# A change to a kernel

A Trainium2 kernel in raw Bass. Each change is traced through the code before it is run; then its result is given, and at the end why.

## The inputs

From the reference program:

~~~python
D_MODEL = 1024
BATCH = 1
SEQ = 512
DEPTH = 1
PLE_DIM = 256
ATTN_HEADS = 8
ATTN_HEAD_DIM = 64
ATTN_WIDTH = ATTN_HEADS * ATTN_HEAD_DIM
Q_BLOCK = 128
CONV_WIDTH = ATTN_WIDTH
CONV_K = 3
N_BRANCH = 2
PEER_HEADS = 8
PEER_NKEYS = 128
PEER_N_EXPERTS = PEER_NKEYS * PEER_NKEYS
PEER_QDIM = 256
PEER_HALF = PEER_QDIM // 2
PEER_TOPK = 16
TOKEN_CHUNK = 128
EPS = 1e-6
IN_SIZES = [ATTN_WIDTH, ATTN_WIDTH, ATTN_WIDTH, ATTN_HEADS,
            CONV_WIDTH, CONV_WIDTH, CONV_WIDTH, D_MODEL, D_MODEL]
IN_TOTAL = sum(IN_SIZES)
IN_SPLITS = np.cumsum(IN_SIZES)[:-1].tolist()
kernel_name = "fox_shortconv_peer_hybrid"
_drawn_inputs = setup_inputs
def setup_inputs(seed: int = 0) -> dict:
    key = jax.random.key(seed)
    ks = jax.random.split(key, 20)
    D = D_MODEL
    f32 = jnp.float32
    nrm = lambda k, shape, s: jax.random.normal(k, shape, f32) * s
    return {
        "x": nrm(ks[0], (BATCH, SEQ, D), 1.0),
        "p": nrm(ks[1], (DEPTH, BATCH, SEQ, PLE_DIM), 1.0),
        "g_mix": 1.0 + nrm(ks[2], (DEPTH, D), 0.02),
        "w_in": nrm(ks[3], (DEPTH, D, IN_TOTAL), D ** -0.5),
        "b_f": jax.random.uniform(ks[4], (DEPTH, ATTN_HEADS), f32, 1.0, 6.0),
        "conv_w": nrm(ks[5], (DEPTH, CONV_K, CONV_WIDTH), CONV_K ** -0.5),
        "w_branch": nrm(ks[6], (DEPTH, N_BRANCH, ATTN_WIDTH, D), ATTN_WIDTH ** -0.5),
        "w_out": nrm(ks[7], (DEPTH, D, D), D ** -0.5),
        "g_ffn": 1.0 + nrm(ks[8], (DEPTH, D), 0.02),
        "w_peer_q": nrm(ks[9], (DEPTH, D, PEER_HEADS, PEER_QDIM), D ** -0.5),
        "peer_k1": nrm(ks[10], (DEPTH, PEER_HEADS, PEER_NKEYS, PEER_HALF), PEER_HALF ** -0.5),
        "peer_k2": nrm(ks[11], (DEPTH, PEER_HEADS, PEER_NKEYS, PEER_HALF), PEER_HALF ** -0.5),
        "peer_u": nrm(ks[12], (DEPTH, PEER_N_EXPERTS, D), D ** -0.5),
        "peer_v": nrm(ks[13], (DEPTH, PEER_N_EXPERTS, D), PEER_HEADS ** -0.5),
        "g_ple": 1.0 + nrm(ks[14], (DEPTH, D), 0.02),
        "w_ple_gate": nrm(ks[15], (DEPTH, D, D), D ** -0.5),
        "w_ple_proj": nrm(ks[16], (DEPTH, PLE_DIM, D), PLE_DIM ** -0.5),
        "g_final": 1.0 + nrm(ks[17], (D,), 0.02),
    }
def setup_inputs(seed=0):
    import zlib
    import numpy as np
    out = dict(_drawn_inputs(seed))
    spreads = {}
    factors = {'g_ple': 42.925, 'g_final': 8.249}
    for name, (base, spread) in spreads.items():
        noise = np.random.default_rng([zlib.crc32(name.encode()), seed]).standard_normal(out[name].shape)
        drawn = base * np.exp(spread * noise) if base else spread * noise
        out[name] = __import__('jax').numpy.asarray(drawn.astype(out[name].dtype))
    for name, factor in factors.items():
        out[name] = (out[name] * factor).astype(out[name].dtype)
    return out
~~~

## The kernel

This version passes the check below. Parts that the changes do not touch are left out, as marked.

~~~python
from contextlib import ExitStack
import concourse.bass as bass
from concourse import mybir
F32 = mybir.dt.float32
F32R = mybir.dt.float32r
BF16 = mybir.dt.bfloat16
U32 = mybir.dt.uint32
ALU = mybir.AluOpType
ACT = mybir.ActivationFunctionType
AX = mybir.AxisListType
P = 128
T = 512
TT = T // P
D = 1024
DC = D // P
HEADS = 8
PAIRS = HEADS // 2
HD = 64
CW = 512
CC = CW // P
TAPS = 3
PH = 8
NK = 128
TOPK = 16
HK = PH * TOPK
EPS = 1e-6
MASKED = -3.0e38
UW = 1024
U_V = 0
U_MIX = U_V + 4
N_MIX = 5 * PAIRS
U_MERGE = U_MIX + N_MIX
N_MERGE = 3 * DC
U_OUT = U_MERGE + N_MERGE
U_PQ = U_OUT + DC
N_PQ = 2 * PH
U_DENSE = U_PQ + N_PQ
GB = 8
GROUPS = NK // GB
EARLY = GROUPS - 1
DENSE = T - P
IN_BUFS = 8
IN_LAG = 4
LEAD = 4
LOW_LAG = 1
POOL_U = 5
PACE = 3.95
TAIL_U = 18
LAST = 4
RING = 8
TILE_ORDER = (1, 2, 3, 0)
BATCH = 16
BATCHES = HK // BATCH
ROWS = 8
ROW_LAG = 5
U_V0 = U_DENSE + NK
U_PLE = U_DENSE + 2 * NK
U_GATE = U_PLE + 3
N_UNITS = U_GATE + DC
END_ORDER = (1, 2, 0, 3)
RAW = 4
SL = 8
MIX = ["q", "k"]
for _i in range(PAIRS):
    MIX += ["C", "x"] + (["q", "k"] if _i < PAIRS - 1 else []) + ["B"]
PAIR_CHUNKS = [36, 36, 40, 32]
AHEAD = 6
def pair_share(pair, s):
    start, n = sum(PAIR_CHUNKS[:pair]), PAIR_CHUNKS[pair]
    ahead = AHEAD if pair == 0 else 0
    def before(s):
        return start if s == 0 else start + ahead + (n - ahead) * s // (2 * TT)
    return range(before(s), before(s + 1))
GT = 32
CH = T // GT
ZERO = 1024
ZEROS = NK * DENSE // ZERO
HEAD_ORDER = [(0, 0), (0, 1), (0, 2), (0, 3), (1, 0), (0, 4), (1, 1), (0, 5), (1, 2), (0, 6)]
HEAD_ORDER += [(2, 0), (1, 3), (0, 7), (2, 1), (1, 4), (2, 2), (1, 5), (2, 3), (1, 6), (2, 4), (1, 7), (2, 5), (2, 6), (2, 7)]
def pace(i):
    return 6 + (i * 4 // 13 if i < 160 else 49 + (i - 160) * 2 // 7)
def picks_at(step):
    return [k for k in range(HK) if (k // 2 if k < BATCH else BATCH // 2 + (k - BATCH) * 7 // 8) == step]
def rows_at(step):
    return [k for k in range(HK) if BATCH // 2 + k * 7 // 8 == step]
def batch_at(step):
    return [b for b in range(BATCHES) if BATCH // 2 + 3 + BATCH * 7 // 8 * b == step]
def low_by_dve(n):
    return n >= U_DENSE + POOL_U + SL
def lows_before(n, by_dve):
    return sum(low_by_dve(k) == by_dve for k in range(n))
EXP_AT = (3, 16, 32, 48)
def peer_block_kernel(nc, xT, pT, stream, w_f, b_f, conv_w, gains, keysT, gate_dram, gelu_dram, outT):
    ctx = ExitStack()
    with ctx:
        def sb(name, shape, dt, where=ctx):
            return where.enter_context(nc.sbuf_tensor(name, shape, dt))
        score_dram = nc.dram_tensor("score_dram", (NK, P, T), F32, kind="Internal").ap()
        gates = nc.dram_tensor("gates", (P, NK, DENSE), F32, kind="Internal").ap()
        def sem(name):
            return ctx.enter_context(nc.semaphore(name))
        x = sb("x", [P, DC, T], F32)
        tokens = ExitStack()
        hh = sb("hh", [P, DC, T], F32R, tokens)
        hl = sb("hl", [P, DC, T], F32R, tokens)
# ... lines 106 to 108 left out
        wh = sb("wh", [P, SL, UW], F32R)
        wl = sb("wl", [P, SL, UW], F32R)
        ones = sb("ones", [P, P], F32)
        mean_w = sb("mean_w", [P, 1], F32)
        eps = sb("eps", [P, 1], F32)
        factor = sb("factor", [P, TT], F32)
# ... lines 115 to 117 left out
        gain = sb("gain", [P, 4, DC], F32)
# ... lines 119 to 121 left out
        sq = sb("sq", [P, 2, T], F32, mix)
        hf = sb("hf", [P, 2, T], F32, mix)
# ... lines 124 to 128 left out
        v_sb = sb("v_sb", [P, TT, CW], F32, att)
# ... lines 130 to 138 left out
        wf = sb("wf", [P, DC, HEADS], F32, att)
        wf_h = sb("wf_h", [P, DC, HEADS], F32R, att)
        wf_l = sb("wf_l", [P, DC, HEADS], F32R, att)
# ... lines 142 to 172 left out
        spare = sb("spare", [P, 2 * TT + 1], F32)
# ... lines 174 to 214 left out
        pairs = [ctx.enter_context(nc.psum_tensor(f"pair{b}", [P, D], F32)) for b in range(4)]
        psum = [pairs[b // 2][:, b % 2 * T:(b % 2 + 1) * T] for b in range(8)]
        x_in = [sem(f"x_in{i}") for i in range(4)]
        const_in = sem("const_in")
        keys_in = sem("keys_in")
        raw_in = [sem(f"raw_in{i}") for i in range(RAW)]
        hi_done = sem("hi_done")
        lo_done = sem("lo_done")
        unit_used = sem("unit_used")
        consts = sem("consts")
        consts2 = sem("consts2")
        sq_ready = sem("sq_ready")
        sq_used = sem("sq_used")
        sum_ready = sem("sum_ready")
        std_ready = sem("std_ready")
        diag_ready = sem("diag_ready")
        row_ready = sem("row_ready")
        hf_ready = sem("hf_ready")
        hh_ready = sem("hh_ready")
        h_ready = sem("h_ready")
        v_out = sem("v_out")
        f_ready = sem("f_ready")
        f_out = sem("f_out")
        f_turned = sem("f_turned")
        f_abs = sem("f_abs")
        f_exp = sem("f_exp")
        f_ln = sem("f_ln")
        logf_ready = sem("logf_ready")
        cum_ready = sem("cum_ready")
        cum_out = sem("cum_out")
        aug_in = [sem(f"aug_in{i}") for i in range(2)]
        mix_act = sem("mix_act")
        mix_dve = sem("mix_dve")
# ... lines 248 to 309 left out
        wf_split = sem("wf_split")
# ... lines 311 to 316 left out
        def by_act(m):
            return sum(k in "qkC" for k in MIX[:m])
        def by_dve(m):
            return sum(k in "xB" for k in MIX[:m])
        def wait_mix_out(eng, m):
            if MIX[m] in "qkC":
                eng.wait_ge(mix_act, by_act(m) + 1)
            else:
                eng.wait_ge(mix_dve, by_dve(m) + 1)
        def wait_low(eng, n):
            if low_by_dve(n):
                eng.wait_ge(low_own, lows_before(n + 1, True))
            else:
                eng.wait_ge(lo_done, lows_before(n + 1, False))
        @block.sync
        def _(sp):
            for i in range(4):
                sp.dma_start(x[:, 2 * i:2 * i + 2, :], xT[2 * i:2 * i + 2].rearrange("c p t -> p c t")).then_inc(x_in[i], 16)
            def load_block(b):
                if b >= IN_BUFS:
                    sp.wait_ge(w_done, b - IN_BUFS + 1)
                elif b == 0:
                    for r in range(TT - 1):
                        sp.wait_ge(scattered[r], 16 * HK)
                sp.wait_ge(score_kept[b % 4], 16 * (b // 4 + 1))
                sp.dma_start(score_in[:, b % IN_BUFS, :], score_dram[b, :, P:]).then_inc(score_back[b % IN_BUFS], 16)
                sp.dma_start(gate[:, b % IN_BUFS, :], gates[:, b, :]).then_inc(gate_in[b % IN_BUFS], 16)
            gates_flat = gates.rearrange("b a t -> b (a t)")
            def clear_gates(i):
                if i == 0:
                    sp.wait_ge(zero_set, 1)
                sp.dma_start(gates_flat[:, ZERO * i:ZERO * (i + 1)], zeros[:]).then_inc(zero_out, 16)
            for n in range(N_UNITS):
                m = n - U_V0
                for i in range(ZEROS):
                    if U_PQ + 9 + i // 2 == n:
                        clear_gates(i)
                if 0 <= m - IN_LAG < NK:
                    load_block(m - IN_LAG)
                if n >= RAW:
                    wait_low(sp, n - RAW)
                if n == U_PLE:
                    sp.dma_start(raw[:, n % RAW, :].rearrange("p (k t) -> p k t", k=2), pT).then_inc(raw_in[n % RAW], 16)
                elif U_PLE < n < U_GATE:
                    sp.dma_start(raw[:, n % RAW, :], stream[U_PLE + 5 * (n - U_PLE - 1)]).then_inc(raw_in[n % RAW], 16)
                elif n >= U_GATE:
                    half, kk = divmod(n - U_GATE, 4)
                    first = U_PLE + 5 * half + 1
                    part = stream[first:first + 4, :, 2 * P * kk:2 * P * (kk + 1)]
                    sp.dma_start(raw[:, n % RAW, :].rearrange("p (j w) -> p j w", j=4),
                                 part.rearrange("j p w -> p j w")).then_inc(raw_in[n % RAW], 16)
                else:
                    sp.dma_start(raw[:, n % RAW, :], stream[n]).then_inc(raw_in[n % RAW], 16)
            for i, tile in enumerate(END_ORDER):
                for half in range(2):
                    k = 2 * i + half
                    sp.wait_ge(out_ready, k + 1)
                    sp.dma_start(outT[4 * half:4 * (half + 1), :, tile * P:(tile + 1) * P].rearrange("c p t -> p c t"),
                                 outb[:, k % 4, :].rearrange("p (c t) -> p c t", c=4)).then_inc(stored[k % 4], 16)
            for i in range(4):
                sp.wait_ge(stored[i], 32)
        @block.gpsimd
        def _(pool):
            nc.gpsimd.memset(mean_w[:], 1.0 / D).then_inc(consts, 1)
            nc.gpsimd.memset(ones[:], 1.0).then_inc(consts, 1)
            nc.gpsimd.memset(eps[:], EPS).then_inc(consts, 1)
            nc.gpsimd.memset(ident[:], 0.0).then_inc(consts, 1)
            nc.gpsimd.memset(tri[:], 1.0).then_inc(consts, 1)
            nc.gpsimd.memset(mask[:], 0.0).then_inc(consts, 1)
            pool.wait_ge(consts, 6)
            nc.gpsimd.affine_select(out=ident[:], in_=ident[:], compare_op=ALU.not_equal, fill=1.0, base=0,
                                    pattern=[[-1, P]], channel_multiplier=1).then_inc(consts2, 1)
# ... lines 389 to 392 left out
            nc.gpsimd.iota(iota_nk[:], pattern=[[1, NK]], base=0, channel_multiplier=0,
                           allow_small_or_imprecise_dtypes=True).then_inc(consts2, 1)
            nc.gpsimd.iota(iota_k[:], pattern=[[1, TOPK]], base=0, channel_multiplier=0,
                           allow_small_or_imprecise_dtypes=True).then_inc(consts2, 1)
            nc.gpsimd.iota(token[:], pattern=[[P, TT]], base=0, channel_multiplier=1,
                           allow_small_or_imprecise_dtypes=True).then_inc(consts2, 1)
            def low(n):
                if low_by_dve(n):
                    return
                pool.wait_ge(hi_done, n + 1)
                nc.gpsimd.tensor_tensor(wl[:, n % SL, :], raw[:, n % RAW, :], wh[:, n % SL, :].bitcast(F32),
                                        ALU.subtract).then_inc(lo_done, 1)
            gate_list = gates.rearrange("b a t -> (b a t)").unsqueeze(1)
            def scatter(i):
# ... lines 407 to 413 left out
                if i == 0 or pace(i) > pace(i - 1):
                    pool.wait_ge(unit_used, U_DENSE + pace(i))
                k = TOPK * h + i % TOPK
                nc.gpsimd.indirect_dma_start(gate_list, bass.IndirectOffsetOnAxis(ap=gate_at[:, r, k:k + 1], axis=0),
                                             gate_val[:, r, k:k + 1], None).then_inc(scattered[r], 16)
            for n in range(U_PQ + SL):
                low(n)
            pool.wait_ge(unit_used, U_PQ)
            nc.gpsimd.memset(zeros[:], 0.0).then_inc(zero_set, 1)
            for n in range(U_PQ + SL, U_DENSE + SL):
# ... lines 424 to 430 left out
            def pick(k):
                nc.gpsimd.indirect_dma_start(picked[:, k:k + 1], None, score_list,
                                             bass.IndirectOffsetOnAxis(ap=score_at[:, k:k + 1], axis=0)).then_inc(picks_in[k // BATCH], 16)
            def fetch_row(k):
                if k >= ROWS:
                    pool.wait_ge(row_added, k - ROWS + 1)
                nc.gpsimd.indirect_dma_start(rows[:, k % ROWS, :], None, row_list,
                                             bass.IndirectOffsetOnAxis(ap=row_at[:, k:k + 1], axis=0)).then_inc(rows_in[k % ROWS], 16)
            pool.wait_ge(pick_ready, 2)
            pool.wait_ge(unit_used, U_V0)
            for i in range(4):
                pool.wait_ge(score_kept[i], 16 * (NK // 4))
            for step in range(NK):
                if step >= 1:
                    pool.wait_ge(unit_used, U_V0 + step)
                for k in picks_at(step):
                    pick(k)
# ... lines 448 to 450 left out
        def _(pe):
            def three(out, ah, al, bh, bl, start, stop):
                nc.tensor.matmul(out, ah, bh, start=start, stop=False)
                nc.tensor.matmul(out, ah, bl, start=False, stop=False)
                return nc.tensor.matmul(out, al, bh, start=False, stop=stop)
            def w(part, n, c):
                return part[:, n % SL, c * P:(c + 1) * P]
            def project(n, bank, c0=0, c1=DC):
                for c in range(c0, c1):
                    if c == 0:
                        wait_low(pe, n)
                    last = three(psum[bank][:], w(wh, n, c), w(wl, n, c), hh[:, c, :], hl[:, c, :], c == 0, c == DC - 1)
                if c1 == DC:
                    last.then_inc(unit_used, 1)
                return last
            def project_pair(n, bank, chunks_ready, before):
                wait_low(pe, n + 1)
                for c in range(DC):
                    pe.wait_ge(chunks_ready, before + c + 1)
                    for k in range(2):
                        last = three(psum[bank + k][:], w(wh, n + k, c), w(wl, n + k, c), hh[:, c, :], hl[:, c, :],
                                     c == 0, c == DC - 1)
                        if c == DC - 1:
                            last.then_inc(unit_used, 1)
            def norm_sums(k):
                pe.wait_ge(sq_used, DC * (k + 1))
                for tt in range(TT):
                    last = nc.tensor.matmul(psum[6][:, tt:tt + 1], rstd[:, tt * P:(tt + 1) * P], mean_w[:], start=True, stop=True)
                last.then_inc(sum_ready, 1)
                for tt in range(TT):
                    cols = slice(tt * P, (tt + 1) * P)
                    pe.wait_ge(diag_ready, TT * k + tt + 1)
                    last = nc.tensor.matmul(psum[7][:, cols], ones[:], rstd[:, cols], start=True, stop=True)
                last.then_inc(row_ready, 1)
            pe.wait_ge(consts2, 6)
            norm_sums(0)
            pe.wait_ge(wf_split, 1)
            for j in range(4):
                wait_low(pe, U_V + j)
                for c in (2 * j, 2 * j + 1):
                    pe.wait_ge(h_ready, c + 1)
                    for tt in range(TT):
                        cols = slice(tt * P, (tt + 1) * P)
                        wc = slice((c % 2) * CW, (c % 2 + 1) * CW)
                        last = three(psum[tt][:], hh[:, c, cols], hl[:, c, cols], wh[:, U_V + j, wc], wl[:, U_V + j, wc],
                                     c == 0, c == DC - 1)
                last.then_inc(unit_used, 1)
            for c in range(DC):
                last = three(psum[4][0:HEADS, :], wf_h[:, c, :], wf_l[:, c, :], hh[:, c, :], hl[:, c, :], c == 0, c == DC - 1)
            last.then_inc(f_ready, 1)
            pe.wait_ge(v_out, 1)
            project(U_MIX, 0)
            pe.wait_ge(f_out, 1)
            for tt in range(TT):
                last = nc.tensor.transpose(psum[5][:, tt * HEADS:(tt + 1) * HEADS], f_row[:, tt * P:(tt + 1) * P],
                                           ident[0:HEADS, 0:HEADS])
            last.then_inc(f_turned, 1)
            project(U_MIX + 1, 1)
            pe.wait_ge(logf_ready, 1)
            for j in range(TT):
                last = nc.tensor.matmul(psum[5][0:HEADS, j * P:T], logf[:, j, :], tri[:, 0:T - j * P],
                                        start=j == 0, stop=j == TT - 1)
            last.then_inc(cum_ready, 1)
            def rows(e):
                return slice(0, HD + 2) if e == 0 else slice(0, P)
            def transposes(g):
                e, qi = (g // TT) % 2, g % TT
                pe.wait_ge(probs_ready, g + 1)
                if g >= 1:
                    pe.wait_ge(pT_out, g)
                for kj in range(qi + 1):
                    last = nc.tensor.transpose(psum[5][:, kj * P:(kj + 1) * P], probs[g % 3][:, kj * P:(kj + 1) * P], ident[:])
                last.then_inc(pT_ready, 1)
            def values(g):
                pair, e, qi = g // (2 * TT), (g // TT) % 2, g % TT
                pe.wait_ge(pT_out, g + 1)
                if g % (2 * TT) == 0 and pair >= 2:
                    pe.wait_ge(pair_out, pair - 1)
                head = 2 * pair + e
                for kj in range(qi + 1):
                    last = nc.tensor.matmul(psum[6 + pair % 2][HD * e:HD * (e + 1), qi * P:(qi + 1) * P],
                                            v_sb[:, kj, head * HD:(head + 1) * HD], probsT[:, kj * P:(kj + 1) * P],
                                            start=kj == 0, stop=kj == qi)
                last.then_inc(pv_done, 1)
            for pair in range(PAIRS):
                for s in range(2 * TT):
# ... lines 537 to 548 left out
                    nc.tensor.matmul(psum[3 + g % 2][:, 0:(qi + 1) * P], qa[rows(e), pair % 2, e, qi * P:(qi + 1) * P],
                                     ka[rows(e), pair % 2, e, 0:(qi + 1) * P], start=True, stop=True).then_inc(logits_ready, 1)
                    if g >= 2:
                        transposes(g - 2)
# ... lines 553 to 564 left out
            for dc in range(DC):
# ... lines 566 to 574 left out
                for br, bh, bl in ((1, conv_h, conv_l), (0, attn_h, attn_l)):
                    if dc == 0 and br == 0:
                        pe.wait_ge(pair_out, PAIRS)
                    for c in range(CC):
                        last = three(psum[b + 2 + br][:], w(wh, n + 2, br * CC + c), w(wl, n + 2, br * CC + c),
                                     bh[:, c, :], bl[:, c, :], c == 0, c == CC - 1)
                last.then_inc(unit_used, 1)
            pe.wait_ge(mg_out, DC - 1)
            project_pair(U_OUT, 0, ml_ready, 0)
            for dc in range(2, DC):
                if dc >= 4:
                    pe.wait_ge(wo_out, dc - 3)
                project(U_OUT + dc, dc % 4)
            norm_sums(1)
            def score(n):
                pe.wait_ge(pq_out, n + 1)
                if n == 0:
                    pe.wait_ge(keys_in, 16)
                if n >= 2:
                    pe.wait_ge(sc_out, n - 1)
                for tt in range(TT):
                    last = nc.tensor.matmul(psum[2 + n % 2][:, tt * NK:(tt + 1) * NK], qT[:, n % 2, tt * P:(tt + 1) * P],
                                            keys[:, n, :], start=True, stop=True)
                last.then_inc(sc_ready, 1)
            pe.wait_ge(wo_out, DC)
            project_pair(U_PQ, 0, h_ready, DC)
            score(0)
# ... lines 602 to 606 left out
            def score_chunk(u, c, which):
                if c == 0 and which == 0:
                    if u < 2:
                        pe.wait_ge(pq_out, N_PQ)
                    else:
                        pe.wait_ge(early_done, u - 1)
                    wait_low(pe, U_DENSE + u)
                weights, halves = ((wh, hh), (wh, hl), (wl, hh))[which]
                last = nc.tensor.matmul(psum[u % 2][:], w(weights, U_DENSE + u, c), halves[:, c, :],
                                        start=c == 0 and which == 0, stop=c == DC - 1 and which == 2)
                if c == DC - 1 and which == 2:
                    last.then_inc(unit_used, 1)
            pe.wait_ge(sc_out, N_PQ)
            def turn_x(tile, pair):
                for c in range(DC):
                    last = nc.tensor.matmul(pairs[pair][:, c * P:(c + 1) * P], x[:, c, tile * P:(tile + 1) * P], ident[:],
                                            start=c % 4 == 0, stop=tile == 0 and c % 4 == 3)
                return last
# ... lines 625 to 634 left out
            def block_values(b, tile):
                at = slice((tile - 1) * P, tile * P)
                for half in range(2):
                    cols = slice(half * T, (half + 1) * T)
                    last = three(pairs[tile][:, cols], act_h[:, b % RING, at], act_l[:, b % RING, at],
                                 wh[:, (U_V0 + b) % SL, cols], wl[:, (U_V0 + b) % SL, cols], False, b == NK - 1)
                return last
            for b in range(NK - LAST):
                wait_low(pe, U_V0 + b)
                pe.wait_ge(wsplit, b + 1)
                for tile in range(1, TT):
# ... lines 646 to 648 left out
                    last = block_values(b, tile)
                last.then_inc(unit_used, 1)
            def turn(rows, pair, done, right=None):
                for c in range(DC):
                    if c == 4 and right is not None:
                        pe.wait_ge(right3, right)
                    last = nc.tensor.transpose(pairs[pair][:, c * P:(c + 1) * P], rows[:, c * P:(c + 1) * P], ident[:])
                    if c % 4 == 3:
                        last.then_inc(done, 1)
            def turn2(i):
                pe.wait_ge(normed2, i + 1)
                if i >= 2:
                    pe.wait_ge(hf2_ready, 2 * (i - 1))
                elif i == 0:
                    pe.wait_ge(wsplit, NK)
                turn(normed[i % 2], i % 2, turned2)
# ... lines 665 to 678 left out
            turn2(2)
            def weights(part, n, parts, k, order):
                return part[:, n % SL, :].rearrange(order, j=4, k=parts)[:, k]
            def embedding(half, tile):
                i = TT * half + tile
                if i >= 2:
                    pe.wait_ge(emb_out, i - 1)
                bank = psum[4 + i % 2].rearrange("p (j w) -> p j w", j=4)
                for k in range(2):
                    at = slice(k * T + tile * P, k * T + (tile + 1) * P)
                    n = U_PLE + 1 + half
                    last = three(bank, wh[:, U_PLE % SL, at], wl[:, U_PLE % SL, at],
                                 weights(wh, n, 2, k, "p (j k w) -> p k j w"), weights(wl, n, 2, k, "p (j k w) -> p k j w"),
                                 k == 0, k == 1)
                last.then_inc(emb_ready, 1)
# ... lines 694 to 717 left out
            def turn3(i):
                pe.wait_ge(left3, i + 1)
                if i >= 2:
                    pe.wait_ge(out_ready, 2 * (i - 1))
                turn(xt[END_ORDER[i]], i % 2, turned3, 1 if i == TT - 1 else None)
# ... lines 723 to 731 left out
        def _(act):
            for dst, src in ((gain, gains), (wf, w_f), (bfb, b_f), (convw, conv_w)):
                act.dma_start(dst[:], src).then_inc(const_in, 16)
            def high(n):
                act.wait_ge(raw_in[n % RAW], 16 * (n // RAW + 1))
                nc.scalar.activation(wh[:, n % SL, :], raw[:, n % RAW, :], ACT.Copy).then_inc(hi_done, 1)
            def next_high(n):
                if n + SL < N_UNITS:
                    act.wait_ge(unit_used, n + 1)
                    high(n + SL)
            def square(k, sqb, c):
                if c >= 2:
                    act.wait_ge(sq_used, DC * k + c - 1)
                nc.scalar.activation(sqb[:, c % 2, :], x[:, c, :], ACT.Square).then_inc(sq_ready, 1)
            def root(k):
                act.wait_ge(sum_ready, k + 1)
                nc.scalar.activation(factor[:], psum[6][:, 0:TT], ACT.Sqrt, bias=eps[:]).then_inc(std_ready, 1)
            def norm(k, hfb, highs=()):
                root(k)
                for c in range(DC):
                    act.wait_ge(hf_ready, DC * k + c + 1)
                    nc.scalar.activation(hh[:, c, :], hfb[:, c % 2, :], ACT.Copy).then_inc(hh_ready, 1)
                    for after, n in highs:
                        if after == c:
                            high(n)
            for c in range(DC):
                act.wait_ge(x_in[c // 2], 16)
                square(0, sq, c)
            high(0)
            norm(0, hf, highs=((0, 1), (2, 2), (4, 3), (6, 4)))
            for n in range(5, SL):
                high(n)
            for n in range(3):
                next_high(U_V + n)
            act.wait_ge(unit_used, U_V + 4)
            for tt in range(TT):
                last = nc.scalar.activation(v_sb[:, tt, :], psum[tt][:], ACT.Copy)
            last.then_inc(v_out, 1)
            next_high(U_V + 3)
            act.wait_ge(f_ready, 1)
            nc.scalar.activation(f_row[:], psum[4][0:HEADS, :], ACT.Copy).then_inc(f_out, 1)
            act.wait_ge(f_abs, 1)
            nc.scalar.activation(fe[:], fa[:], ACT.Exp, scale=-1.0).then_inc(f_exp, 1)
            act.wait_ge(f_exp, 1)
            nc.scalar.activation(fa[:], fe[:], ACT.Ln, bias=ones[:, 0:1]).then_inc(f_ln, 1)
            def gate_rows(pair):
                if pair == 0:
                    act.wait_ge(cum_out, 2)
                if pair >= 2:
                    act.wait_ge(logits_ready, 2 * TT * (pair - 1))
                for e, (rq, rk) in enumerate(((HD, HD + 1), (0, 1))):
                    h = 2 * pair + e
                    act.dma_start(qa[rq:rq + 1, pair % 2, e, :], cum[h:h + 1, :]).then_inc(aug_in[pair % 2], 16)
                    act.dma_start(ka[rk:rk + 1, pair % 2, e, :], ncum[h:h + 1, :]).then_inc(aug_in[pair % 2], 16)
            def mix_out(m):
                act.wait_ge(unit_used, U_MIX + m + 1)
                kind = MIX[m]
                pair = (m + 3) // 5 if kind in "qk" else (m - 2) // 5
                if kind == "C":
                    if pair >= 1:
                        act.wait_ge(mix_dve, 2 * pair - 1)
                    nc.scalar.activation(c_in, psum[m % 3][:], ACT.Copy).then_inc(mix_act, 1)
                    return
                dst = qa if kind == "q" else ka
# ... lines 796 to 810 left out
            def probs_out(g):
                act.wait_ge(pT_ready, g + 1)
                if g >= 1:
                    act.wait_ge(pv_done, g)
                qi = g % TT
                nc.scalar.activation(probsT[:, 0:(qi + 1) * P], psum[5][:, 0:(qi + 1) * P], ACT.Copy).then_inc(pT_out, 1)
            for pair in range(PAIRS):
                for s in range(2 * TT):
# ... lines 819 to 866 left out
            def score_out(n):
                act.wait_ge(sc_ready, n + 1)
                if n >= 2:
                    act.wait_ge(sc_used, n - 1)
                nc.scalar.activation(scores[:, n % 2], psum[2 + n % 2][:].rearrange("p (t n) -> p t n", t=TT),
                                     ACT.Copy).then_inc(sc_out, 1)
# ... lines 873 to 881 left out
            def scores_out(u):
                act.wait_ge(unit_used, U_DENSE + u + 1)
                if u >= 4:
                    act.wait_ge(score_kept[u % 4], 16 * (u // 4))
                nc.scalar.activation(gout[:, u % 4, :], psum[u % 2][:], ACT.Copy).then_inc(early_done, 1)
                next_high(U_DENSE + u)
                act.wait_ge(early_done, u + 1)
                act.dma_start(score_dram[u], gout[:, u % 4, :]).then_inc(score_kept[u % 4], 16)
            def act_bank(b):
                return psum[6 + b % 2 if b < LEAD else b % 2][:, 0:DENSE]
            def gelu(b):
                if b >= NK:
                    return
                act.wait_ge(score_back[b % IN_BUFS], 16 * (b // IN_BUFS + 1))
                if b == LEAD:
                    act.wait_ge(early_done, NK)
                elif 2 <= b < LEAD or b > LEAD + 1:
                    act.wait_ge(wsplit, b - 1)
                nc.scalar.activation(act_bank(b), score_in[:, b % IN_BUFS, :], ACT.Gelu).then_inc(gelu_done, 1)
            def high_act(b):
                if b >= NK:
                    return
                act.wait_ge(w_done, b + 1)
                if b >= RING:
                    act.wait_ge(unit_used, U_V0 + b - RING + 1)
                nc.scalar.activation(act_h[:, b % RING, :], act_bank(b), ACT.Copy).then_inc(wcopy, 1)
# ... lines 908 to 932 left out
            def std_of(tile):
                if tile == 0:
                    act.wait_ge(row_added, HK)
                else:
                    act.wait_ge(x_copied, tile)
                    act.wait_ge(squared2, tile)
                nc.scalar.activation(squares[:], xt[tile], ACT.Square, accum_out=ssq2[:, tile:tile + 1]).then_inc(squared2, 1)
                act.wait_ge(squared2, tile + 1)
                nc.scalar.activation(std2[:, tile:tile + 1], ssq2[:, tile:tile + 1], ACT.Sqrt, bias=eps[:],
                                     scale=1.0 / D).then_inc(std2_ready, 1)
            def high2(i):
                cols = slice(END_ORDER[i] * P, (END_ORDER[i] + 1) * P)
                for half in range(2):
                    act.wait_ge(hf2_ready, 2 * i + half + 1)
                    nc.scalar.activation(hh[:, 4 * half:4 * (half + 1), cols],
                                         hf2[:, half, :].rearrange("p (c t) -> p c t", c=4), ACT.Copy).then_inc(hh2_ready, 1)
            def embeddings(half, tiles):
                for tile in tiles:
                    i = TT * half + tile
                    act.wait_ge(emb_ready, i + 1)
                    nc.scalar.activation(emb[half][:, tile, :], psum[4 + i % 2], ACT.Copy).then_inc(emb_out, 1)
# ... lines 954 to 973 left out
            def std3_of(i):
                act.wait_ge(squared3, TT + i + 1)
                nc.scalar.activation(std3[:, i:i + 1], ssq3[:, 1, i:i + 1], ACT.Sqrt, bias=bias3[:, i:i + 1],
                                     scale=1.0 / D).then_inc(std3_ready, 1)
            for step in range(2 * TT):
                half, i = divmod(step, TT)
# ... lines 980 to 998 left out
            right = xt[END_ORDER[TT - 1]][:, T:D]
            nc.scalar.activation(right, right, ACT.Copy, scale=std3[:, TT - 1:TT]).then_inc(right3, 1)
        @block.vector
        def _(dve):
            chain = [0]
            def mark(ins):
                chain[0] += 1
                ins.then_inc(dve_own, 1)
            def link(ins):
                mark(ins)
                dve.wait_ge(dve_own, chain[0])
            def add_square(k, sqb, c):
                dve.wait_ge(sq_ready, DC * k + c + 1)
                if c == 0:
                    nc.vector.tensor_copy(rstd[:], sqb[:, 0, :]).then_inc(sq_used, 1)
                else:
                    dve.wait_ge(sq_used, DC * k + c)
                    nc.vector.tensor_tensor(rstd[:], rstd[:], sqb[:, c % 2, :], ALU.add).then_inc(sq_used, 1)
            def norm(k, hfb):
                dve.wait_ge(std_ready, k + 1)
                link(nc.vector.reciprocal(factor[:], factor[:]))
                for tt in range(TT):
                    nc.vector.tensor_scalar(rstd[:, tt * P:(tt + 1) * P], ident[:], factor[:, tt:tt + 1], None,
                                            ALU.mult).then_inc(diag_ready, 1)
                dve.wait_ge(row_ready, k + 1)
                if k == 3:
                    for c in range(DC):
                        nc.vector.scalar_tensor_tensor(out=outb[:, c, :], in0=x[:, c, :], scalar=gain[:, k, c:c + 1],
                                                       in1=psum[7][:], op0=ALU.mult, op1=ALU.mult).then_inc(out_ready, 1)
                    return
                for c in range(DC + 1):
                    if c < DC:
                        if c >= 2:
                            dve.wait_ge(h_ready, DC * k + c - 1)
                        nc.vector.scalar_tensor_tensor(out=hfb[:, c % 2, :], in0=x[:, c, :], scalar=gain[:, k, c:c + 1],
                                                       in1=psum[7][:], op0=ALU.mult, op1=ALU.mult).then_inc(hf_ready, 1)
                    if c >= 1:
                        dve.wait_ge(hf_ready, DC * k + c)
                        dve.wait_ge(hh_ready, DC * k + c)
                        nc.vector.tensor_tensor(hl[:, c - 1, :], hfb[:, (c - 1) % 2, :], hh[:, c - 1, :].bitcast(F32),
                                                ALU.subtract).then_inc(h_ready, 1)
            for c in range(DC):
                if c == 4:
                    dve.wait_ge(const_in, 64)
                    link(nc.vector.tensor_copy(wf_h[:], wf[:]))
                    nc.vector.tensor_tensor(wf_l[:], wf[:], wf_h[:].bitcast(F32), ALU.subtract).then_inc(wf_split, 1)
                add_square(0, sq, c)
            norm(0, hf)
            link(nc.vector.memset(qa[0:HD, :, 1, :], 0.0))
            link(nc.vector.memset(ka[0:HD, :, 1, :], 0.0))
            nc.vector.memset(qa[0:2, :, 1, :], 1.0)
            nc.vector.memset(ka[0:2, :, 1, :], 1.0)
            nc.vector.memset(qa[HD:HD + 2, :, 0, :], 1.0)
            nc.vector.memset(z[:, 0:TAPS - 1], 0.0)
            link(nc.vector.memset(ka[HD:HD + 2, :, 0, :], 1.0))
            nc.vector.memset(nmax[:], 0.0).then_inc(rows_ready, 1)
            dve.wait_ge(f_turned, 1)
            link(nc.vector.tensor_tensor(fz[:], psum[5][:, 0:TT * HEADS].rearrange("p (t h) -> p t h", t=TT),
                                         bfb[:].unsqueeze(1).to_broadcast([P, TT, HEADS]), ALU.add))
            link(nc.vector.tensor_scalar(fe[:], fz[:], -1.0, None, ALU.mult))
            nc.vector.tensor_tensor(fa[:], fz[:], fe[:], ALU.max).then_inc(f_abs, 1)
            link(nc.vector.tensor_scalar(fz[:], fz[:], 0.0, None, ALU.min))
            dve.wait_ge(f_ln, 1)
            nc.vector.tensor_tensor(logf[:], fz[:], fa[:], ALU.subtract).then_inc(logf_ready, 1)
            dve.wait_ge(cum_ready, 1)
            nc.vector.tensor_copy(cum[:], psum[5][0:HEADS, :]).then_inc(cum_out, 1)
            nc.vector.tensor_scalar(ncum[:], psum[5][0:HEADS, :], -1.0, None, ALU.mult).then_inc(cum_out, 1)
            def mix_out(m):
                kind, pair = MIX[m], (m - 2) // 5
                dve.wait_ge(unit_used, U_MIX + m + 1)
                if kind == "x":
                    dve.wait_ge(mix_act, by_act(m))
                    nc.vector.tensor_tensor(z[:, TAPS - 1:], psum[m % 3][:], c_in, ALU.mult).then_inc(mix_dve, 1)
                    dve.wait_ge(mix_dve, by_dve(m) + 1)
                    link(nc.vector.tensor_scalar(cv, z[:, 2:2 + T], convw[:, 2, pair:pair + 1], None, ALU.mult))
# ... lines 1074 to 1076 left out
                    return
                nc.vector.tensor_tensor(cv, psum[m % 3][:], cv, ALU.mult).then_inc(mix_dve, 1)
                dve.wait_ge(mix_dve, by_dve(m) + 1)
                link(nc.vector.tensor_copy(conv_h[:, pair, :], cv))
                link(nc.vector.tensor_tensor(conv_l[:, pair, :], cv, conv_h[:, pair, :].bitcast(F32), ALU.subtract))
            def pair_done(pair):
                dve.wait_ge(pv_done, 2 * TT * (pair + 1))
                bank = psum[6 + pair % 2]
                link(nc.vector.tensor_copy(attn_h[:, pair, :], bank[:]))
                nc.vector.tensor_tensor(attn_l[:, pair, :], bank[:], attn_h[:, pair, :].bitcast(F32),
                                        ALU.subtract).then_inc(pair_out, 1)
            for pair in range(PAIRS):
                for s in range(2 * TT):
# ... lines 1090 to 1099 left out
                    nc.vector.tensor_reduce(nmax[:, g % 3:g % 3 + 1], bank[:, 0:(qi + 1) * P], AX.X, ALU.max,
                                            negate=True).then_inc(max_ready, 1)
                    dve.wait_ge(exp_done, g + 1)
                    link(nc.vector.reciprocal(rsum[:, g % 3:g % 3 + 1], rsum[:, g % 3:g % 3 + 1]))
                    row = probs[g % 3][:, 0:(qi + 1) * P]
                    nc.vector.tensor_scalar(row, row, rsum[:, g % 3:g % 3 + 1], None, ALU.mult).then_inc(probs_ready, 1)
                    if pair >= 1 and s == 3:
                        pair_done(pair - 1)
            pair_done(PAIRS - 1)
            def split_merged(c):
                dve.wait_ge(mg_out, c + 1)
                dve.wait_ge(mh_ready, c + 1)
                nc.vector.tensor_tensor(hl[:, c, :], merged[:, c, :], hh[:, c, :].bitcast(F32), ALU.subtract).then_inc(ml_ready, 1)
            for dc in range(DC):
                b = 4 * (dc % 2)
                if dc == DC - 1:
                    for c in range(DC - 1):
                        split_merged(c)
                dve.wait_ge(unit_used, U_MERGE + 3 * dc + 3)
                dve.wait_ge(sig_done, 2 * dc + 2)
                mark(nc.vector.tensor_tensor(sig_a[:, dc % 2, :], psum[b + 2][:], sig_a[:, dc % 2, :], ALU.mult))
# ... lines 1121 to 1130 left out
            def low(n):
                dve.wait_ge(hi_done, n + 1)
                nc.vector.tensor_tensor(wl[:, n % SL, :], raw[:, n % RAW, :], wh[:, n % SL, :].bitcast(F32),
                                        ALU.subtract).then_inc(low_own, 1)
            routed = [0.0]
            low_due = [U_DENSE + POOL_U + SL]
            def beside(us):
                routed[0] += us
                if routed[0] >= PACE:
                    routed[0] -= PACE
                    low(low_due[0])
                    low_due[0] += 1
# ... lines 1143 to 1220 left out
            def act_bank(b):
                return psum[6 + b % 2 if b < LEAD else b % 2][:, 0:DENSE]
            def weigh(b):
                if b >= NK:
                    return
                dve.wait_ge(gelu_done, b + 1)
                dve.wait_ge(gate_in[b % IN_BUFS], 16 * (b // IN_BUFS + 1))
                bank = act_bank(b)
                nc.vector.tensor_tensor(bank, bank, gate[:, b % IN_BUFS, :], ALU.mult).then_inc(w_done, 1)
            def low_act(b):
                if b >= NK:
                    return
                dve.wait_ge(wcopy, b + 1)
                nc.vector.tensor_tensor(act_l[:, b % RING, :], act_bank(b), act_h[:, b % RING, :].bitcast(F32),
                                        ALU.subtract).then_inc(wsplit, 1)
            def add_row(k):
                dve.wait_ge(rows_in[k % ROWS], 16 * (k // ROWS + 1))
                if k == 0:
                    dve.wait_ge(sum_copied, 1)
                else:
                    dve.wait_ge(row_added, k)
                nc.vector.scalar_tensor_tensor(out=sparse_sum[:], in0=rows[:, k % ROWS, :], scalar=pick_w[:, k:k + 1],
                                               in1=sparse_sum[:], op0=ALU.mult, op1=ALU.add).then_inc(row_added, 1)
# ... lines 1244 to 1262 left out
            def copy_x(tile):
                if tile == TT - 1:
                    dve.wait_ge(unit_used, U_PLE)
                else:
                    dve.wait_ge(v_done, tile)
                nc.vector.tensor_copy(xt[tile], pairs[tile][:]).then_inc(x_copied, 1)
            def scale2(i):
                tile = END_ORDER[i]
                dve.wait_ge(std2_ready, tile + 1)
                link(nc.vector.reciprocal(std2[:, tile:tile + 1], std2[:, tile:tile + 1]))
                if i >= 2:
                    dve.wait_ge(turned2, 2 * (i - 1))
                nc.vector.tensor_scalar(normed[i % 2], xt[tile], std2[:, tile:tile + 1], None, ALU.mult).then_inc(normed2, 1)
            def gained(bank, k, half):
                return (bank.rearrange("p (c t) -> p c t", c=4),
                        gain[:, k, 4 * half:4 * (half + 1)].unsqueeze(2).to_broadcast([P, 4, P]))
            def gain2(i):
                for half in range(2):
                    dve.wait_ge(turned2, 2 * i + half + 1)
                    if i >= 1:
                        dve.wait_ge(hl2_ready, 2 * (i - 1) + half + 1)
                    bank, g = gained(psum[2 * (i % 2) + half], 2, half)
                    nc.vector.tensor_tensor(hf2[:, half, :].rearrange("p (c t) -> p c t", c=4), bank, g, ALU.mult).then_inc(hf2_ready, 1)
            def split2(i):
                cols = slice(END_ORDER[i] * P, (END_ORDER[i] + 1) * P)
                for half in range(2):
                    dve.wait_ge(hh2_ready, 2 * i + half + 1)
                    high = hh[:, 4 * half:4 * (half + 1), cols].bitcast(F32)
                    nc.vector.tensor_tensor(hl[:, 4 * half:4 * (half + 1), cols], hf2[:, half, :].rearrange("p (c t) -> p c t", c=4),
                                            high, ALU.subtract).then_inc(hl2_ready, 1)
# ... lines 1293 to 1313 left out
            def scale3(i):
                dve.wait_ge(std3_ready, i + 1)
                nc.vector.reciprocal(std3[:, i:i + 1], std3[:, i:i + 1]).then_inc(rstd3_ready, 1)
                dve.wait_ge(rstd3_ready, i + 1)
                part = xt[END_ORDER[i]][:, 0:T] if i == TT - 1 else xt[END_ORDER[i]]
                nc.vector.tensor_scalar(part, part, std3[:, i:i + 1], None, ALU.mult).then_inc(left3, 1)
            def out(i):
                for half in range(2):
                    k = 2 * i + half
                    dve.wait_ge(turned3, k + 1)
                    if k >= 4:
                        dve.wait_ge(stored[k % 4], 16)
                    bank, g = gained(psum[2 * (i % 2) + half], 3, half)
                    nc.vector.tensor_tensor(outb[:, k % 4, :].rearrange("p (c t) -> p c t", c=4), bank, g, ALU.mult).then_inc(out_ready, 1)
# ... lines 1328 to 1352 left out
    def tiles(w):
        k, n = w.shape
        return w.reshape(k // P, P, n // P, P).transpose(2, 1, 0, 3).reshape(n // P, P, -1)
# ... lines 1356 to 1382 left out
def kernel(**inputs):
# ... lines 1384 to 1401 left out
    args = {n: nc.dram_tensor(n, v.shape, mybir.dt.from_np(v.dtype), kind="ExternalInput").ap() for n, v in arrays.items()}
    gate_dram = nc.dram_tensor("gate_dram", (CH, P, NK, GT), F32, kind="Internal").ap()
    gelu_dram = nc.dram_tensor("gelu_dram", (GB * EARLY, P, T), F32, kind="Internal").ap()
    outT = nc.dram_tensor("outT", (DC, P, T), F32, kind="ExternalOutput").ap()
# ... lines 1406 to 1409 left out
~~~

## The check

Each version is built for the chip and then run in the instruction-level simulator with its race detector on. The run must end, and the outputs must be finite and agree with the reference within bounds. A version can fail by a data race, a semaphore race, a deadlock, NaN or inf, wrong values, a read of memory that it has not written, or a refusal by the build. The simulator fills memory that was never written with NaN and refuses most reads of bytes that still belong to an earlier tile.

## Change 1, to the kernel above

~~~diff
--- before.py
+++ after.py
@@ -232,6 +232,8 @@
         hf_ready = sem("hf_ready")
         hh_ready = sem("hh_ready")
         h_ready = sem("h_ready")
+        xh_ready = sem("xh_ready")
+        xl_ready = sem("xl_ready")
         v_out = sem("v_out")
         f_ready = sem("f_ready")
         f_out = sem("f_out")
@@ -330,7 +332,7 @@
                 eng.wait_ge(lo_done, lows_before(n + 1, False))
         @block.sync
         def _(sp):
-            for i in range(4):
+            def load_x(i):
                 sp.dma_start(x[:, 2 * i:2 * i + 2, :], xT[2 * i:2 * i + 2].rearrange("c p t -> p c t")).then_inc(x_in[i], 16)
             def load_block(b):
                 if b >= IN_BUFS:
@@ -348,6 +350,8 @@
                 sp.dma_start(gates_flat[:, ZERO * i:ZERO * (i + 1)], zeros[:]).then_inc(zero_out, 16)
             for n in range(N_UNITS):
                 m = n - U_V0
+                for i in {0: (0,), 1: (1,), 2: (2, 3)}.get(n, ()):
+                    load_x(i)
                 for i in range(ZEROS):
                     if U_PQ + 9 + i // 2 == n:
                         clear_gates(i)
@@ -477,25 +481,37 @@
                 for tt in range(TT):
                     last = nc.tensor.matmul(psum[6][:, tt:tt + 1], rstd[:, tt * P:(tt + 1) * P], mean_w[:], start=True, stop=True)
                 last.then_inc(sum_ready, 1)
+            def norm_rows(k):
                 for tt in range(TT):
                     cols = slice(tt * P, (tt + 1) * P)
                     pe.wait_ge(diag_ready, TT * k + tt + 1)
                     last = nc.tensor.matmul(psum[7][:, cols], ones[:], rstd[:, cols], start=True, stop=True)
                 last.then_inc(row_ready, 1)
+            def values(j, part, weights, first, last_part):
+                for c in (2 * j, 2 * j + 1):
+                    if part is hl:
+                        pe.wait_ge(xl_ready, c + 1)
+                    elif first:
+                        pe.wait_ge(xh_ready, c + 1)
+                    for tt in range(TT):
+                        last = nc.tensor.matmul(psum[tt][:], part[:, c, tt * P:(tt + 1) * P],
+                                                weights[:, U_V + j, (c % 2) * CW:(c % 2 + 1) * CW],
+                                                start=first and c == 0, stop=last_part and c == DC - 1)
+                return last
             pe.wait_ge(consts2, 6)
-            norm_sums(0)
+            for j in range(4):
+                pe.wait_ge(hi_done, U_V + j + 1)
+                values(j, hh, wh, True, False)
+                if j == 1:
+                    norm_sums(0)
+                values(j, hl, wh, False, False)
+                wait_low(pe, U_V + j)
+                values(j, hh, wl, False, True).then_inc(unit_used, 1)
+                if j == 1:
+                    norm_rows(0)
             pe.wait_ge(wf_split, 1)
-            for j in range(4):
-                wait_low(pe, U_V + j)
-                for c in (2 * j, 2 * j + 1):
-                    pe.wait_ge(h_ready, c + 1)
-                    for tt in range(TT):
-                        cols = slice(tt * P, (tt + 1) * P)
-                        wc = slice((c % 2) * CW, (c % 2 + 1) * CW)
-                        last = three(psum[tt][:], hh[:, c, cols], hl[:, c, cols], wh[:, U_V + j, wc], wl[:, U_V + j, wc],
-                                     c == 0, c == DC - 1)
-                last.then_inc(unit_used, 1)
             for c in range(DC):
+                pe.wait_ge(h_ready, c + 1)
                 last = three(psum[4][0:HEADS, :], wf_h[:, c, :], wf_l[:, c, :], hh[:, c, :], hl[:, c, :], c == 0, c == DC - 1)
             last.then_inc(f_ready, 1)
             pe.wait_ge(v_out, 1)
@@ -586,6 +602,7 @@
                     pe.wait_ge(wo_out, dc - 3)
                 project(U_OUT + dc, dc % 4)
             norm_sums(1)
+            norm_rows(1)
             def score(n):
                 pe.wait_ge(pq_out, n + 1)
                 if n == 0:
@@ -750,22 +767,39 @@
                 root(k)
                 for c in range(DC):
                     act.wait_ge(hf_ready, DC * k + c + 1)
+                    if k == 0:
+                        act.wait_ge(unit_used, U_V + c // 2 + 1)
                     nc.scalar.activation(hh[:, c, :], hfb[:, c % 2, :], ACT.Copy).then_inc(hh_ready, 1)
                     for after, n in highs:
                         if after == c:
                             high(n)
-            for c in range(DC):
-                act.wait_ge(x_in[c // 2], 16)
-                square(0, sq, c)
-            high(0)
-            norm(0, hf, highs=((0, 1), (2, 2), (4, 3), (6, 4)))
-            for n in range(5, SL):
-                high(n)
+            def plain_high(c):
+                nc.scalar.activation(hh[:, c, :], x[:, c, :], ACT.Copy, scale=gain[:, 0, c:c + 1]).then_inc(xh_ready, 1)
+            act.wait_ge(consts, 6)
+            nc.scalar.activation(spare[:, 0:1], eps[:], ACT.Sqrt)
+            act.wait_ge(const_in, 64)
+            for i in range(2):
+                act.wait_ge(x_in[i], 16)
+                plain_high(2 * i)
+                plain_high(2 * i + 1)
+                if i == 0:
+                    high(0)
+                square(0, sq, 2 * i)
+                square(0, sq, 2 * i + 1)
+            high(1)
+            for i in range(2, 4):
+                act.wait_ge(x_in[i], 16)
+                square(0, sq, 2 * i)
+                square(0, sq, 2 * i + 1)
+            for c in range(4, DC):
+                plain_high(c)
+            high(2)
+            norm(0, hf, highs=((0, 3), (1, 4), (2, 5), (3, 6), (4, 7)))
             for n in range(3):
                 next_high(U_V + n)
             act.wait_ge(unit_used, U_V + 4)
             for tt in range(TT):
-                last = nc.scalar.activation(v_sb[:, tt, :], psum[tt][:], ACT.Copy)
+                last = nc.scalar.activation(v_sb[:, tt, :], psum[tt][:], ACT.Copy, scale=factor[:, tt:tt + 1])
             last.then_inc(v_out, 1)
             next_high(U_V + 3)
             act.wait_ge(f_ready, 1)
@@ -1037,12 +1071,21 @@
                         dve.wait_ge(hh_ready, DC * k + c)
                         nc.vector.tensor_tensor(hl[:, c - 1, :], hfb[:, (c - 1) % 2, :], hh[:, c - 1, :].bitcast(F32),
                                                 ALU.subtract).then_inc(h_ready, 1)
-            for c in range(DC):
-                if c == 4:
-                    dve.wait_ge(const_in, 64)
-                    link(nc.vector.tensor_copy(wf_h[:], wf[:]))
-                    nc.vector.tensor_tensor(wf_l[:], wf[:], wf_h[:].bitcast(F32), ALU.subtract).then_inc(wf_split, 1)
+            def plain_low(c):
+                dve.wait_ge(xh_ready, c + 1)
+                nc.vector.scalar_tensor_tensor(out=hl[:, c, :], in0=x[:, c, :], scalar=gain[:, 0, c:c + 1],
+                                               in1=hh[:, c, :].bitcast(F32), op0=ALU.mult, op1=ALU.subtract).then_inc(xl_ready, 1)
+            for i in range(2):
+                plain_low(2 * i)
+                plain_low(2 * i + 1)
+                add_square(0, sq, 2 * i)
+                add_square(0, sq, 2 * i + 1)
+            for c in range(4, DC):
                 add_square(0, sq, c)
+            for c in range(4, DC):
+                plain_low(c)
+            link(nc.vector.tensor_copy(wf_h[:], wf[:]))
+            nc.vector.tensor_tensor(wf_l[:], wf[:], wf_h[:].bitcast(F32), ALU.subtract).then_inc(wf_split, 1)
             norm(0, hf)
             link(nc.vector.memset(qa[0:HD, :, 1, :], 0.0))
             link(nc.vector.memset(ka[0:HD, :, 1, :], 0.0))
~~~

### Trace

1. The hunks in order.
- Two semaphores are added, `xh_ready` and `xl_ready`.
- SP: the four x loads become `load_x(i)`, issued at n=0 (i=0), n=1 (i=1) and n=2 (i=2,3), before the raw load of that n.
- PE: `norm_sums` is cut into `norm_sums` (bank 6) and `norm_rows` (bank 7). The v units now use plain halves of x·gain in `hh`/`hl`, accumulated in banks 0 to 3. The f matmuls wait for `h_ready` per chunk.
- PE: `norm_rows(1)` is added after `norm_sums(1)`.
- ACT: norm(0) waits for `unit_used` before each `hh` write. `plain_high`, a Sqrt into `spare[:, 0:1]`, new orders of squares and highs, and `scale=factor[:, tt:tt + 1]` on v are added.
- DVE: `plain_low` is added, the squares are reordered, and the wf split moves later, without its own `const_in` wait.

2. SP. For n=0..3 there is no `wait_low`, since `n >= RAW` is false. So x_in[0..3] each get 16 by n=2, and nothing that ACT needs before them stands in front. At n=4 SP waits for low 0, which Pool makes after `hi_done` 1. ACT reaches `high(0)` after x_in[0] and `const_in`. That path is free.

3. ACT start. `act.wait_ge(consts, 6)` is met by six Pool memsets, and Pool waits only for the same count. `eps` is therefore written before the Sqrt reads it. `const_in` reaches 64 from the four DMAs that ACT issued earlier, so `gain` is present for `plain_high`. The `scale` is a [P,1] operand, which the Trainium skill's ScalarE page allows as a per-partition pointer. The Sqrt writes `spare`, allocated in `ctx`. Its other uses, and whether it reuses bytes of an earlier closed stack, lie in lines left out; no printed line conflicts.

4. Squares by hand. ACT order: plain 0,1; high 0; sq 0,1; plain 2,3; sq 2,3; high 1; sq 4..7; plain 4..7; high 2. DVE order: low 0,1; add 0,1; low 2,3; add 2,3; add 4..7; low 4..7.
- sq 2 waits for `sq_used` 1, from add 0, which needs `xh_ready` 2 and `sq_ready` 1, both already issued.
- sq 4 waits for `sq_used` 3 from add 2. DVE first needs `xh_ready` 4, given before sq 2.
- sq 7 waits for 6, from add 5.
- plain 4..7 wait for nothing, and low 4..7 follow. No cycle.

The chunk order of both sides is 0..7, so `xh_ready` c+1 and `xl_ready` c+1 name chunk c correctly.

5. Does DVE read `x`, `gain` or `wf` too early without `const_in`? `plain_low(c)` waits for `xh_ready` c+1, and ACT raises that after `x_in` and `const_in` 64. The wf copy follows low 7. All three are covered through ACT. `scalar_tensor_tensor` computes x·gain − hh, the remainder of the rounded high half, with all operands in SBUF.

6. PE, j=0. It waits for `hi_done` 1, then `xh_ready` 1,2, and multiplies `hh`·`wh`. The start flag is set for c=0 only, once in each bank 0..3. Next are `hl`·`wh` after `xl_ready` 1,2, then `hh`·`wl` after low 0. `unit_used` becomes 1. The stop flag falls only at c=7 of the third product, j=3. The three products are those of `three`, in another order. Every later matmul has start false, so the sum holds by the accumulation rule on the skill's PSUM page.

7. PE, j=1. `hi_done` 2 and `xh_ready` 4 come, then `norm_sums(0)` waits for `sq_used` 8. By step 4 that needs nothing from PE. It writes bank 6. Could its start flags clear the open groups? The zero region is one bank, and the groups are in banks 0 to 3, so no. After `unit_used` 2, `norm_rows(0)` waits for `diag_ready` 1..4. ACT `root(0)` comes after high 2, whose raw_in[2] is filled at n=2; `sum_ready` is already raised. DVE reaches norm(0) after low 7 and the wf split. Neither waits for PE beyond `sum_ready`, so bank 7 gets its rows. DVE overwrites `rstd` only after `std_ready`, hence after PE's sum matmuls. `ident` is covered for DVE by `consts2` → PE → `sum_ready` → `std_ready`.

8. The riskiest overlap: norm(0) writes normalised `hh` where PE and DVE still use the plain half. For c=0, ACT waits for `hf_ready` 1 and `unit_used` 1. Unit 0's last matmul reads `hh` chunks 0,1, and PE had waited for `xl_ready` 2, so DVE's read of `hh` is also past. For c=4 it waits for 3, for c=7 for 4. DVE writes `hl[:, c]` after `hh_ready` c+1, which inherits the same wait, so PE's reads of the plain `hl` are past too. DVE's `h_ready` wait protects the two hf slots as before.

9. Can those `unit_used` waits close a cycle? For c=0, 1 is due before `norm_rows`; high 3 then follows. c=2 needs 2, also before `norm_rows`. c=4 needs 3: PE j=2 needs `hi_done` 3 (high 2) and low 2. c=6 needs 4: PE j=3 needs `hi_done` 4 (high 3, issued after c=0) and low 3. High 4 after c=1 needs raw slot 0 refilled at n=4, which needs low 0; high 5 needs low 1, high 6 low 2, high 7 low 3. Pool's low(3) needs high 3 only. Each dependency points to earlier work.

10. Names in the PE block: `values(j, ...)` is called five lines on, and the later `def values(g)` rebinds the name only afterwards, ahead of its own calls. The printed calls match their definitions. The inner `values` loop has its own `last`.

11. v scale. `root(0)` writes `factor`, DVE inverts it with `link`, and ACT has since passed `hf_ready`, which follows that link. The partition of psum[tt] is the token in tile tt, and `factor[:, tt]` was summed for the same tokens, so (x·gain·w)·factor equals the old v. A per-token factor belongs only to v, whose output has tokens on partitions; f and all mix units use normalised `hh`/`hl`. For f, PE waits for `h_ready` 1..8, and `project(U_MIX, 0)` comes after those and `v_out`.

12. Weight slots. `next_high(0)` rewrites wh slot 0 after `unit_used` 1, raised on the last `hh`·`wl` matmul. The skill's TensorE page states that matmuls complete in program order, so all of unit 0's reads are past. Pool's low 8 follows `hi_done` 9 and inherits this. Bank 0 is overwritten by `project` only after `v_out`.

13. norm(1). `norm_sums(1)` and `norm_rows(1)` stand together with the old waits, and the ACT guard is limited by `if k == 0`. The counts on `h_ready` stay at 8 per norm, as `project_pair(U_PQ, 0, h_ready, DC)` needs. `unit_used`, `hi_done`, `xh_ready` and `xl_ready` each have one engine raising them.

14. Weighing. No printed line leads to a fault. The riskiest access is the in-place rewrite of `hh`/`hl`, closed by `act.wait_ge(unit_used, U_V + c // 2 + 1)`. What remains is the placement and other use of `spare`, and the semaphore total, both in lines left out. The forecast is a pass.

Verdict before the run: it passes the check (chance of passing: 82 in 100).

### Result

The version passed the check. It also gave the right result on a Trainium2 chip.

## Why change 1 passed

A near version failed with a data race:

~~~text
RaceCondition: Single-core race (core 0)
READ(eps) without proper synchronization with prior op WRITE(eps) which is Pool instruction #7, but this READ is only synchronized with Pool instructions through #4.
Prior Instruction I-1310 :  PL Memset out=[dt.float32@eps_set:[[1, 128], [1, 1]]] mode=Const constant=897988541  update:S[consts]++1
Current Instruction I-12484 : ACT Activation out=[dt.float32@spare_set:[[9, 128], [1, 1]]] in=[dt.float32@eps_set:[[1, 128], [1, 1]], 0, 1, 0] func=ActivationFunctionType.Sqrt 
~~~

From that version to this one:

~~~diff
--- before.py
+++ after.py
@@ -776,4 +776,5 @@
             def plain_high(c):
                 nc.scalar.activation(hh[:, c, :], x[:, c, :], ACT.Copy, scale=gain[:, 0, c:c + 1]).then_inc(xh_ready, 1)
+            act.wait_ge(consts, 6)
             nc.scalar.activation(spare[:, 0:1], eps[:], ACT.Sqrt)
             act.wait_ge(const_in, 64)
~~~

The change adds an early read of `eps`: `nc.scalar.activation(spare[:, 0:1], eps[:], ACT.Sqrt)`, placed before any PE result reaches ACT. The line that keeps it right is `act.wait_ge(consts, 6)`. Pool raises `consts` once for each of six memsets, one of which writes `eps`, so the count of 6 covers that write.

The near version differs only by lacking this wait, and its message names the pair: the Pool Memset of `eps` and the ACT Sqrt into `spare`. In the kernel before the change, ACT first read `eps` in `root(0)`, behind `sum_ready`; PE raised that only after `pe.wait_ge(consts2, 6)`, and Pool had waited for `consts` 6 before the operations that raise `consts2`.

The wider risk is the reuse of `hh` and `hl`. They hold plain halves for v and normalised halves afterwards. `act.wait_ge(unit_used, U_V + c // 2 + 1)` holds each `hh` overwrite until the PE unit that read the chunk is done, and `hl` inherits this through `hh_ready`. No run of a version without that wait is shown. The deciding rule, that a read needs a wait covering the write, comes from the message; the count of 6 comes from the code.

The trace in hindsight. The forecast was right. Step 3 closed the access that the near version fails on, with the right line and six memsets; step 8 closed the overwrite of `hh` and `hl`. One false detail: step 10 says "called five lines on", while the first call is the fourth line after `return last`; the name binding it argues is unaffected. Step 14 ranks the `hh`/`hl` rewrite as riskiest and does not list `eps`, though step 3 had covered it. The doubts of steps 3 and 14 about `spare` and the semaphore total rested on left-out lines; the pass settles them for the build and the simulator, and the chip run gave the right result.

To carry over. When a change adds an early instruction on one engine that reads a constant set by another engine, check that a wait in front of it covers that write, since the older reads may have been ordered only through a later chain.
